# A change to a kernel

A Trainium2 kernel in raw Bass. Each change is traced through the code before it is run; then its result is given, and at the end why.

## The inputs

From the reference program:

~~~python
D_MODEL = 1024
BATCH = 1
SEQ = 256
DEPTH = 2
N_EVEN = (DEPTH + 1) // 2
N_ODD = DEPTH // 2
CHUNK = 64
CONV_K = 4
LN_EPS = 1e-5
NORM_EPS = 1e-6
RET_H = 4
RET_DK = D_MODEL // 8
RET_DV = D_MODEL // 4
ROPE_BASE = 10000.0
ML_H = 4
ML_DK = D_MODEL // 8
ML_DV = D_MODEL // 4
GLA_H = 4
GLA_DK = D_MODEL // 8
GLA_DV = D_MODEL // 4
GLA_RANK = 16
GLA_TAU = 16.0
SSD_HEADDIM = 64
SSD_DINNER = D_MODEL
SSD_H = SSD_DINNER // SSD_HEADDIM
SSD_GROUPS = 4
SSD_HPG = SSD_H // SSD_GROUPS
SSD_N = 128
N_EXPERTS = 16
N_EXPERT_GROUPS = 4
EXPERTS_PER_GROUP = N_EXPERTS // N_EXPERT_GROUPS
TOP_K = 2
GROUP_SCORE_TOPK = 2
D_FF = D_MODEL // 2
DEEPNORM_ALPHA = (2.0 * DEPTH) ** 0.25
DEEPNORM_BETA = (8.0 * DEPTH) ** -0.25
RET_SPLITS = (RET_H * RET_DK, RET_H * RET_DK, RET_H * RET_DV, RET_H * RET_DV)
ML_SPLITS = (ML_H * ML_DK, ML_H * ML_DK, ML_H * ML_DV, ML_H * ML_DV, ML_H, ML_H)
P_AB = sum(RET_SPLITS) + sum(ML_SPLITS)
MIX_AB = RET_H * RET_DV + ML_H * ML_DV
~~~

The reference program's inputs, by name, type and shape:

~~~text
x: float32 [1, 256, 1024]
positions: int32 [1, 256]
w_in_ab: float32 [1, 1024, 6152]
ret_norm_g: float32 [1, 1024]
ml_conv_w: float32 [1, 4, 1024]
ml_conv_b: float32 [1, 1024]
ml_b_i: float32 [1, 4]
ml_b_f: float32 [1, 4]
ml_norm_g: float32 [1, 1024]
w_out_ab: float32 [1, 2048, 1024]
w_in_cd: float32 [1, 1024, 6176]
gla_w_alpha: float32 [1, 16, 512]
gla_b_alpha: float32 [1, 512]
gla_norm_g: float32 [1, 1024]
ssd_conv_w: float32 [1, 4, 2048]
ssd_conv_b: float32 [1, 2048]
ssd_dt_bias: float32 [1, 16]
ssd_a_log: float32 [1, 16]
ssd_d: float32 [1, 16]
ssd_norm_g: float32 [1, 1024]
w_out_cd: float32 [1, 2048, 1024]
w_router: float32 [1024, 16]
b_router: float32 [16]
moe_w_gate: float32 [2, 16, 1024, 512]
moe_w_up: float32 [2, 16, 1024, 512]
moe_w_down: float32 [2, 16, 512, 1024]
ln_mix_g: float32 [2, 1024]
ln_mix_b: float32 [2, 1024]
ln_ffn_g: float32 [2, 1024]
ln_ffn_b: float32 [2, 1024]
~~~

## The kernel

This version passes the check below. Parts that the changes do not touch are left out, as marked.

~~~python
from contextlib import ExitStack
import numpy as np
import concourse.bass as bass
from concourse import mybir
F32 = mybir.dt.float32
I32 = mybir.dt.int32
ALU = mybir.AluOpType
ACT = mybir.ActivationFunctionType
AX = mybir.AxisListType
P = 128
SEQ = 256
TB = SEQ // P
D = 1024
KC = D // P
UNIT = 512
HEADS = 4
# ... lines 17 to 23 left out
SSD_HD = 64
GLA_RANK = 16
MIX = 2048
CAUSAL = SEQ + P
# ... lines 28 to 49 left out
LOG_GAMMA = [float(np.log(1.0 - 2.0 ** (-5.0 - h))) for h in range(HEADS)]
C_ID, C_FREQ, C_CAP = 0, 128, 129
# ... lines 52 to 55 left out
C_ALL = C_RES + P
def shape_constants():
    c = np.zeros((P, C_ALL), np.float32)
    c[:, C_ID:C_ID + P] = np.eye(P)
# ... lines 60 to 84 left out
LAYER_UNITS = len(AB_UNITS) + OUT_UNITS
# ... lines 86 to 88 left out
def build(nc, a, out):
    with ExitStack() as ctx:
        def sb(name, shape, dt=F32):
            return ctx.enter_context(nc.sbuf_tensor(name, shape, dt))
        def sem(name):
            return ctx.enter_context(nc.semaphore(name))
        ctx.enter_context(nc.allow_non_contiguous_dma(reason="a few small parameter loads"))
        bank = [ctx.enter_context(nc.psum_tensor(f"bank{i}", [P, 512], F32)) for i in range(8)]
        ring = sb("ring", [P, RING, KC * UNIT])
        consts = sb("consts", [P, C_ALL])
# ... lines 99 to 101 left out
        tok = sb("tok", [P, 4, TB, D])
# ... lines 103 to 109 left out
        w_alpha = sb("w_alpha", [GLA_RANK, HEADS * DK])
# ... lines 111 to 115 left out
        edge = sb("edge", [P, 2, HEADS])
        hits = sb("hits", [P, TB, 25])
        low = sb("low", [P, TB])
        ml_bias = sb("ml_bias", [HEADS, 2])
# ... lines 120 to 125 left out
        gate_row = spare[0:16, 2 * CAUSAL:2 * CAUSAL + 5 * SEQ].rearrange("p (r n) -> p r n", n=SEQ)
        ones_col = sb("ones_col", [P, 1])
        gate_col = sb("gate_col", [P, 2, TB, 16])
# ... lines 129 to 138 left out
        ones_row = ones_col[0:16, 0:1].to_broadcast([16, SEQ])
        ident = consts[:, C_ID:C_ID + P]
        residual = consts[:, C_RES:C_RES + P]
        cap = consts[:, C_CAP:C_CAP + CAUSAL]
        cmask = consts[:, C_MASK:C_MASK + CAUSAL]
        dist = consts[:, C_DIST:C_DIST + CAUSAL]
        fold = consts[:, C_FOLD:C_FOLD + 2 * EXPERTS]
        zero_row = cap[0:1, 0:P]
# ... lines 147 to 157 left out
        xdt = tok[:, 0, :, :]
# ... lines 159 to 161 left out
        weight_mix = [[by_chunk(x[:, 4 * i:4 * i + 4, :], SEQ) for i in range(2)]
                      for x in (rows_of(tok[:, 2, :, :]), feat[:, 0:8, :])]
        conv_raw = rows_of(tok[:, 3, :, :])
        token_mix = (token_mix, [by_chunk(conv_raw[:, r:r + 2, :], P) for r in (0, 2, 4, 6)])
        dec = yT[:, 0:6, :].rearrange("p a t -> p (a t)").rearrange("p (r n) -> p r n", n=CAUSAL)
        by_head = lambda x: x.rearrange("p a t -> p (a t)").rearrange("p (r n) -> p r n", n=CAUSAL)
        ssd_dec = (spare[:, 0:4 * CAUSAL].rearrange("p (r n) -> p r n", n=CAUSAL), tok[:, 1, :, :].rearrange("p a t -> p (a t)")[:, 0:4 * CAUSAL]
                   .rearrange("p (r n) -> p r n", n=CAUSAL))
        inv_rms = feat[:, 6:8, :]
# ... lines 171 to 176 stand in the diff
        sil = flat(feat[:, 8:10, :])
        hid = flat(feat[:, 10:12, :])
        hid_t = flat(feat[:, 12:14, :]).rearrange("p (k n) -> p k n", n=P)
        ye = feat[:, 14:22, :].rearrange("p (t a) n -> p t (a n)", t=TB)
        selw = feat[:, 22, :].rearrange("p (t n) -> p t n", t=TB)
        selw_t = feat[:, 23, :].rearrange("p (t n) -> p t n", t=TB)
        sel = tok[:, 1, 0, :].rearrange("p (t e n) -> p t e n", t=TB, n=SLOTS)
# ... lines 184 to 199 left out
        early = ((as_unit(yT[:, 0:8, :]), as_unit(yT[:, 8:16, :])), (as_unit(tok[:, 0, :, :]), as_unit(tok[:, 3, :, :])),
                 (spare[:, :].rearrange("p (k n) -> p k n", n=FF), as_unit(tok[:, 2, :, :])))
        EARLY = len(early)
        early_rows = tok[:, 1, 1, :].rearrange("p (k n) -> p k n", n=FF)
        EARLY_IN = 16 * (2 * EARLY + 1)
        lnp = tok[:, 2, :, :]
        ready = [sem(f"bank{i}_ready") for i in range(8)]
        stored = [sem(f"bank{i}_stored") for i in range(8)]
# ... lines 208 to 231 left out
        dec_arg = sem("dec_arg")
# ... lines 233 to 238 left out
        gate_a = sem("gate_a")
# ... lines 240 to 254 left out
        cum_in = sem("cum_in")
        cum_used = sem("cum_used")
        sq_arg = sem("sq_arg")
        sq_ready = sem("sq_ready")
# ... lines 259 to 264 stand in the diff
        first_done = sem("first_done")
        product_done = sem("product_done")
        first_copied = sem("first_copied")
        copied = sem("copied")
# ... lines 269 to 290 left out
            def claim(self, eng, i, b, k):
                if k:
                    eng.wait_ge(self.stored[b], i * MORE_USES[b] + k)
        uses = [0] * 8
        plan = {}
# ... lines 296 to 298 left out
        def job(name, *banks):
            plan[name] = {b: uses[b] for b in banks}
            for b in banks:
                uses[b] += 1
                behind[name, b], fast_uses[b] = fast_uses[b], 0
# ... lines 304 to 345 left out
        for n in range(2):
            pair_job(f"ab{n}")
        job("gate_sum", 4)
        job("gates", 5)
# ... lines 350 to 356 stand in the diff
        for hd in range(2):
            job(f"y_ret{hd}", 6 + hd % 2)
        for hd in range(2, 4):
            job(f"s_ret{hd}", 4 + hd % 2)
        for hd in range(2, 4):
# ... lines 362 to 364 left out
        for hd in range(2):
            job(f"s_ml{hd}", 4 + hd % 2)
        for hd in range(2):
            job(f"y_ml{hd}", 6 + hd % 2)
        for hd in range(2, 4):
            job(f"s_ml{hd}", 4 + hd % 2)
        for hd in range(2, 4):
# ... lines 372 to 386 left out
        for hd in range(2):
            job(f"s_gla{hd}", 4 + hd % 2)
        for hd in range(2):
            job(f"y_gla{hd}", 6 + hd % 2)
        for hd in range(2, 4):
            job(f"s_gla{hd}", 4 + hd % 2)
        for hd in range(2, 4):
# ... lines 394 to 411 left out
        def wait_ready(eng, name, b):
            eng.wait_ge(ready[b], plan[name][b] + 1)
        def wait_stored(eng, name, b):
            eng.wait_ge(stored[b], plan[name][b] + 1)
# ... lines 416 to 420 left out
        def freed(n, half=1):
            layer, u = divmod(n, LAYER_UNITS + MOE_UNITS)
            if u < 12:
                name = ("ab", "cd")[layer] + str(u)
# ... lines 425 to 446 left out
        par_list = [
            (consts[:, C_CAP:], a["consts"][:, C_CAP:]),
            (pos_i, a["positions"].to_broadcast([P, SEQ])),
# ... lines 450 to 460 left out
            (tail_ab[:, :, 0:2 * HEADS], a["w_in_ab"][0, :, AB_TAIL:AB_TAIL + 2 * HEADS].rearrange("(k p) n -> p k n", p=P)),
            (w_router[:, :, :], a["w_router"].rearrange("(p k) n -> p k n", p=P)),
            (b_router[:, :], a["b_router"].rearrange("(o n) -> o n", o=1).to_broadcast([P, EXPERTS])),
# ... lines 464 to 469 left out
        second_list = [
# ... lines 471 to 476 left out
            (ssd_d[:, :], a["ssd_d"].to_broadcast([P, SSD_HEADS])),
        ]
        LATE_UNITS = ("ab8", "ab9", "ab10", "ab11", "cd10", "cd11")
        def unit_of(name):
            return unit_no(("ab", "cd").index(name[:2]), int(name[2:]))
# ... lines 482 to 490 left out
        def place(name, t, c):
            if name in tok_sets:
                i, half = tok_sets[name]
                return tok[:, i, t, half * 512 + c * SEQ:half * 512 + (c + 1) * SEQ]
# ... lines 495 to 504 left out
        def _(sp):
# ... lines 506 to 508 left out
            sp.dma_start(consts[:, 0:C_CAP], a["consts"][:, 0:C_CAP]).then_inc(ident_in, 16)
# ... lines 510 to 519 left out
            for layer, (units, w_out) in enumerate(((AB_UNITS, "w_out_ab"), (CD_UNITS, "w_out_cd"))):
                for u, (name, c0) in enumerate(units):
# ... lines 522 to 534 left out
                n0 = unit_no(layer, LAYER_UNITS)
# ... lines 536 to 540 left out
                def stream_two(n, k, src, half, es=range(2)):
                    for e in es:
                        rows = slice(half * k // 2, (half + 1) * k // 2)
                        if half and n + e == n0 + 6 * EARLY_PAIR + EARLY:
# ... lines 545 to 548 left out
                def stream_part(i, j):
                    src, _, k = pair[j]
                    if i == PAIRS - 1 and j == 4:
                        for c in range(k):
                            for e in range(2):
                                n = n0 + 6 * i + j + e
# ... lines 555 to 559 left out
                    for half in range(2):
                        stream_two(n0 + 6 * i + j, k, src[layer, 2 * i:2 * i + 2], half, es)
                def stream_quarters():
                    n = n0 + 6
# ... lines 564 to 578 left out
                for half in range(2):
                    stream_two(n0, KC, gate[layer, 0:2], half)
# ... lines 581 to 589 left out
                for half in range(2):
                    stream_two(n0 + 2, KC, up[layer, 0:2], half)
                sp.wait_ge(out_used, layer * (OUT_UNITS - 1) + 2)
                fetch_early(0, 0)
                for half in range(2):
                    stream_two(n0 + 4, FF // P, down[layer, 0:2], half)
# ... lines 596 to 607 left out
                with sp.If(load > SLOTS):
                    at = n0 + 6 * (PAIRS - 2)
# ... lines 610 to 613 left out
                    with sp.Fori(0, PASSES - 1) as p:
                        with sp.Fori(0, QUADS) as i:
                            for half in range(2):
                                sp.wait_ge(more.slots, p * PAIRS + i * 2 + (half + 1))
                                for j, (src, e, k) in enumerate(pair):
                                    n = n0 + j
# ... lines 620 to 622 left out
                    for j, (src, e, k) in enumerate(pair):
                        sp.dma_start(slot(n0 + j, k), src[layer, 2 * (PAIRS - 2) + e]) \
                            .then_inc(more.full[(n0 + j) % RING], 16)
# ... lines 626 to 637 left out
        def _(pool):
# ... lines 639 to 641 left out
            for dst, src in par_list[2:PAR_FIRST]:
                pool.dma_start(dst, src).then_inc(rows_in, 16)
            def mix_weights(name):
                unit, w = fast[name], unit_weights(name)
# ... lines 646 to 652 stand in the diff
            for n, (g, b, l) in enumerate(lns):
                if n == 1:
                    for k in plan["ffn0"]:
                        wait_ready(pool, "ffn0", k)
                elif n == 3:
# ... lines 658 to 660 left out
                else:
                    mix_weights("cd2")
                    pool.wait_ge(gate_ok, 2)
                    pool.dma_start(cum_out, gate_row[0:SSD_HEADS, 3, :]).then_inc(cum_stored, 16)
                    for unit in ("cd3", "cd4", "cd5"):
                        mix_weights(unit)
                    pool.wait_ge(cum_stored, 16)
                    pool.wait_ge(product_done, 5 * fast["cd5"] + 5)
                    for half in range(2):
                        if half:
                            mix_weights("cd10")
                            pool.wait_ge(cum_used, 1)
                        rows = cum_out[half * KC:(half + 1) * KC, :].rearrange("(o h) t -> o (h t)", o=1)
                        pool.dma_start(cum_rows.rearrange("p r n -> p (r n)"), rows.to_broadcast([P, KC * SEQ])) \
                            .then_inc(cum_in, 16)
                    mix_weights("cd11")
                    pool.wait_ge(cum_used, 2)
                pool.dma_start(lnp[:, 0, :], a[g][l:l + 1, :].to_broadcast([P, D])).then_inc(ln_in, 16)
                pool.dma_start(lnp[:, 1, :], a[b][l:l + 1, :].to_broadcast([P, D])).then_inc(ln_in, 16)
# ... lines 680 to 686 left out
        def _(pe):
            def claim(name, b):
                if plan[name][b]:
                    pe.wait_ge(stored[b], plan[name][b])
                units = behind[name, b]
                if units and b in (1, 2):
                    pe.wait_ge(combined, 3 * units - (2 if b == 1 else 0))
                elif units:
                    pe.wait_ge(copied, 3 * (units if (units - 1) % 2 == (b == 3) else units - 1))
            def mm(o, l, r, start=True, stop=True):
                return nc.tensor.matmul(o, l, r, start=start, stop=stop)
            def turn_h(tag):
                for t in range(TB):
                    pe.wait_ge(x_in[t], 16)
                    for j in range(2):
                        for q, b in enumerate(plan[f"{tag}{j}"]):
# ... lines 703 to 718 left out
            def feature_unit(name, n, columns, qs=range(2), lead=None):
                unit_in(n)
                w = ring[:, n % RING, :].rearrange("p (k n) -> p k n", k=KC)
                for q in qs:
                    b = list(plan[name])[q]
                    claim(name, b)
                    for m in (2 * q, 2 * q + 1):
                        for k in range(KC):
# ... lines 727 to 730 left out
                            last = mm(bank[b][:, (m % 2) * SEQ:(m % 2 + 1) * SEQ], columns(w, k, m), hT[:, k, :],
                                      k == 0, k == KC - 1)
                    last.then_inc(ready[b], 1)
            def token_unit(name, n, ts=range(TB), ks=range(KC)):
                unit_in(n)
                w = ring[:, n % RING, :].rearrange("p (k n) -> p k n", k=KC)
                for t in ts:
                    b = list(plan[name])[t]
                    for k in ks:
# ... lines 740 to 743 left out
                        last = mm(bank[b][:, :], hT[:, k, t * P:(t + 1) * P], w[:, k, :], k == 0, k == KC - 1)
# ... lines 745 to 804 left out
            def weights_out(layer, u, t, ks=range(4), halves=range(2), done=False):
# ... lines 806 to 808 left out
                for k in ks:
                    if k == 2 and t == 0:
                        rest_in(n)
                    for half in halves:
# ... lines 813 to 815 left out
                        last = mm(bank[b][:, :], yT[:, 4 * u + k, t * P:(t + 1) * P],
# ... lines 817 to 822 left out
            def y_turn(layer, n):
# ... lines 824 to 828 left out
                src = tok[:, 1 if n < 2 else 3, :, :]
                for q, b in enumerate(plan[name]):
# ... lines 831 to 837 left out
            def values(name, b, n_prob, v, start_cols=0, width=DV, n_heads=1, den=None, tell=True, slots=None):
                for t in range(TB):
                    for j in range(t + 1):
                        lhs = slots[:, t * P:(t + 1) * P] if j == 0 else slots[:, SEQ:SEQ + P]
                        last = mm(bank[b][:, t * DV + start_cols:t * DV + start_cols + width], lhs, v(j),
                                  j == 0, j == t)
                return last
            def score_group(b, kk, qq, parts, start=True, stop=True):
                for j in range(2):
                    last = mm(bank[b][:, j * SEQ:j * SEQ + SEQ - j * P], kk[parts, j * P:(j + 1) * P],
# ... lines 848 to 850 left out
            def keep_busy(b, count):
                for _ in range(count):
                    mm(bank[b][:, 0:SEQ], w_logit[:, 0:4, :].rearrange("p k n -> p (k n)"),
# ... lines 854 to 861 left out
            for (src, n_rows), b in zip(((rows_ab, ROWS_AB["n"]), (rows_cd, ROWS_CD["n"])), plan["params"]):
                claim("params", b)
                nc.tensor.transpose(bank[b][:, 0:n_rows], src[:, :], consts[0:n_rows, C_ID:C_ID + n_rows]) \
# ... lines 865 to 867 left out
            def column_groups(name, w):
                b = first_of(name)
                claim(name, b)
                for q in range(2):
                    for j in range(4):
                        last = mm(bank[b][SLOTS * j:SLOTS * (j + 1), 0:SEQ], w[:, 4 * q + j, :], hT[:, 4 * q + j, :],
                                  q == 0, q == 1)
                last.then_inc(ready[b], 1)
            def fold_groups(name, of, count):
# ... lines 877 to 879 left out
                for q in range(2):
                    last = mm(bank[b][0:count, q * SEQ:(q + 1) * SEQ], fold[:, q * count:(q + 1) * count], sums4)
                last.then_inc(ready[b], 1)
            column_groups("gate_sum", tail_ab)
            def gate_turns():
                b0 = first_of("gate_cols")
                claim("gate_cols", b0)
                pe.wait_ge(gate_ok, 1)
                for q, row in enumerate((2, 4)):
                    for t in range(TB):
                        last = nc.tensor.transpose(bank[b0][:, (q * TB + t) * 16:(q * TB + t) * 16 + HEADS],
# ... lines 891 to 903 stand in the diff
                pe.wait_ge(fix_in, 1)
                mm(bank[b0][:, 0:4 * EXPERTS], all_ones, route[:, 4:6, :, :].rearrange("p a t e -> p (a t e)")) \
                    .then_inc(ready[b0], 1)
            def s_ret(hd):
# ... lines 908 to 911 left out
                for j in range(2):
                    for c in range(2):
                        last = mm(bank[b][:, j * SEQ:j * SEQ + SEQ - j * P],
# ... lines 915 to 917 left out
            def y_ret(hd):
# ... lines 919 to 923 left out
                values("", b, 0, lambda j: tok[:, 0, j, hd * DV:(hd + 1) * DV],
# ... lines 925 to 931 left out
            def y_ml(hd):
# ... lines 933 to 938 left out
                for t in range(TB):
                    for j in range(t + 1):
                        mm(bank[bd][:, 400 + t:401 + t],
                           slots[:, t * P:(t + 1) * P] if j == 0 else slots[:, SEQ:SEQ + P], ones_col[:, :],
                           j == 0, j == t)
                values("", b, 0, lambda j: tok[:, 2, j, hd * DV:(hd + 1) * DV], slots=slots) \
                    .then_inc(ready[b], 1)
            first_product("ab2", unit_no(0, 2))
            fold_groups("gates", "gate_sum", HEADS)
# ... lines 948 to 990 left out
            def turn_z(layer, t):
                for half in range(2):
                    wait_stored(pe, f"mix{layer}", 2 * t + half)
                for q, b in enumerate(plan[f"turn{layer}{t}"]):
# ... lines 995 to 998 left out
            def router(layer, t):
                claim(f"router{layer}{t}", 6)
                pe.wait_ge(fix_ready, layer + 1)
                for q, b in enumerate(plan[f"turn{layer}{t}"]):
                    wait_stored(pe, f"turn{layer}{t}", b)
                    for j in range(4):
                        last = mm(bank[6][SLOTS * j:SLOTS * (j + 1), 0:P], w_logit[:, 4 * q + j, :],
                                  zT[t][:, 4 * q + j, :], q == 0, q == 1)
                last.then_inc(ready[6], 1)
            def logits(layer, t):
                claim(f"logits{layer}{t}", 7)
                wait_stored(pe, f"router{layer}{t}", 6)
                mm(bank[7][:, 0:EXPERTS], stage[t], fold[:, 0:EXPERTS]).then_inc(ready[7], 1)
            def ranks(layer, t):
                claim(f"rank{layer}{t}", 6)
                pe.wait_ge(rank_in, TB * layer + t + 1)
                mm(bank[6][:, 0:EXPERTS], cmask[:, 0:P], route[:, 2, t, :])
                mm(bank[6][:, EXPERTS:2 * EXPERTS], all_ones, route[:, 2, t, :]).then_inc(ready[6], 1)
            def pull(layer, half, t, j):
# ... lines 1018 to 1023 left out
                for c in range(2):
                    last = mm(bank[b][:, c * SEQ:(c + 1) * SEQ], h[:, t, 2 * j + c:D:KC],
# ... lines 1026 to 1067 left out
            def dense_pair(b, rows, wt, chunks, cols=slice(0, FF), mid=None):
                for k in range(chunks):
                    for e in range(2):
                        last = mm(bank[b][e * 2 * SLOTS:(e + 1) * 2 * SLOTS, :], rows(k, e), wt[e](k)[:, cols],
# ... lines 1072 to 1086 left out
            def experts(layer):
                n0 = unit_no(layer, LAYER_UNITS)
# ... lines 1089 to 1095 left out
                def weights(pair, j, k):
# ... lines 1097 to 1099 left out
                    n = n0 + 6 * pair + j
# ... lines 1101 to 1111 left out
                def by_halves(b, k, wt, cols):
                    for z in range(TB):
                        for e in range(2):
                            g = 2 * z + e
                            last = mm(bank[b][SLOTS * g:SLOTS * (g + 1), :],
# ... lines 1117 to 1252 left out
            def more_experts(layer, it, i):
                w = mores[layer]
                n0 = unit_no(layer, LAYER_UNITS)
# ... lines 1256 to 1298 left out
            def overflow(layer, pending, load):
                more = mores[layer]
                n0 = unit_no(layer, LAYER_UNITS)
                with pe.If(load > SLOTS):
# ... lines 1303 to 1312 left out
                    for j in range(6):
                        pe.wait_ge(more.full[(n0 + j) % RING], 16 * ((PASSES - 1) * PAIRS + 1))
# ... lines 1315 to 1367 left out
            def y_gla(hd):
# ... lines 1369 to 1373 left out
                values("", b, 0, lambda j: tok[:, 0, j, hd * DV:(hd + 1) * DV],
# ... lines 1375 to 1412 left out
            def y_ssd(g):
# ... lines 1414 to 1419 left out
                for c in range(2):
                    if c == 0:
                        pe.wait_ge(prob_ready, HEADS + g + 1)
# ... lines 1423 to 1433 left out
            def sq_ssd(g):
# ... lines 1435 to 1437 left out
                for c in range(2):
                    last = mm(bank[b][:, 0:SEQ], all_ones, yT[:, KC + 2 * g + c, :], c == 0, c == 1)
# ... lines 1440 to 1481 left out
        def _(act):
            steps = [0]
            roots = [0]
            def step(ins):
                ins.then_inc(act_step, 1)
                steps[0] += 1
# ... lines 1488 to 1498 left out
            def token_unit(name, f, ts=range(TB)):
                i, half = tok_sets[name]
                for t in ts:
                    b = list(plan[name])[t]
                    wait_ready(act, name, b)
                    fn(tok[:, i, t, half * 512:(half + 1) * 512], bank[b][:, :], f).then_inc(stored[b], 1)
# ... lines 1505 to 1513 left out
            def activate(name, f):
                i, half = tok_sets[name]
                for t in range(TB):
                    wait_unit(act, name, t)
                    x = tok[:, i, t, half * 512:(half + 1) * 512]
# ... lines 1519 to 1526 left out
            def conv_end(first, ms, n_done):
                for i, m in enumerate(ms):
                    act.wait_ge(conv_sum, n_done + i + 1)
                    fn(feat[:, first + m, :], feat[:, first + m, :], ACT.Silu).then_inc(conv_done, 1)
            def root(e, src, t=None):
# ... lines 1532 to 1536 left out
                step(fn(rstd[:, r], src[:, r], ACT.Ln, bias=eps[:, e:e + 1]))
                settle()
                fn(rstd[:, r], rstd[:, r], ACT.Exp, scale=-0.5).then_inc(rstd_ready, 1)
            def y_turns(layer, cols, parts):
                for n in parts:
                    b = list(plan[f"yturn{layer}_{n}"])[1]
                    wait_ready(act, f"yturn{layer}_{n}", b)
                    for k in range(2):
                        c = 4 * n + 2 + k
                        ins = fn(yT[:, c, :], bank[b][:, k * SEQ:(k + 1) * SEQ], ACT.Copy, scale=cols[:, c:c + 1])
                        step(ins) if k == 0 else ins.then_inc(stored[b], 1)
# ... lines 1548 to 1569 left out
            act.wait_ge(gate_a, 1)
            step(fn(gate_row[0:HEADS, 1, :], gate_row[0:HEADS, 1, :], ACT.Exp, scale=-1.0))
            settle()
            fn(gate_row[0:HEADS, 1, :], gate_row[0:HEADS, 1, :], ACT.Ln, bias=1.0).then_inc(gate_b, 1)
            sum_copy("ab2", 0, 1)
            first_copy("ab3")
            act.wait_ge(gate_a, 2)
            fn(gate_row[0:HEADS, 4, :], gate_row[0:HEADS, 4, :], ACT.Exp, scale=-1.0).then_inc(gate_ok, 1)
            sum_copy("ab2", 2)
            act.wait_ge(rot_ready, 4)
            for hd in range(HEADS):
                if hd == 2:
                    sum_copy("ab3", 0)
                fn(dec[:, hd, :], dist, ACT.Exp, scale=LOG_GAMMA[hd]).then_inc(dec_done, 1)
            sum_copy("ab3", 1)
# ... lines 1585 to 1593 stand in the diff
                fn(mlexp[:, hd, :], mlexp[:, hd, :], ACT.Exp).then_inc(dec_done, 1)
            sum_copy("ab4", 2)
            sum_copy("ab5", 0)
            activate("ab4", ACT.Silu)
# ... lines 1598 to 1738 left out
            act.wait_ge(gate_a, 3)
            step(fn(gate_row[0:16, 2, :], gate_row[0:16, 1, :], ACT.Exp, scale=-1.0))
            settle()
            step(fn(gate_row[0:16, 2, :], gate_row[0:16, 2, :], ACT.Ln, bias=1.0))
            fn(ssd_par[:, 1:2], ssd_par[:, 1:2], ACT.Exp).then_inc(gate_b, 1)
            sum_copy("cd2", 0)
            act.wait_ge(gate_a, 4)
            step(fn(flat(gtmp), flat(gtmp), ACT.Exp, scale=-1.0))
# ... lines 1747 to 1753 stand in the diff
                fn(k_far[:, hd % 2, :], bcum[:, hd, 0:P], ACT.Exp, scale=-1.0 / GLA_TAU,
                   bias=edge[:, 0, hd:hd + 1]).then_inc(kexp, 1)
            def gla_blocks(hd):
                if hd:
                    wait_ready(act, f"s_gla{hd - 1}", first_of(f"s_gla{hd - 1}"))
                for i in range(SEQ // GLA_BLOCK):
                    s, k = i // 4 * P, 8 * hd + i
                    fn(k_blocks[:, i, :], bcum[:, hd, s:s + P], ACT.Exp, scale=-1.0 / GLA_TAU,
                       bias=gate_col[:, 0, :, :].rearrange("p a b -> p (a b)")[:, k:k + 1]).then_inc(kexp, 1)
            sum_copy("cd2", 1)
            first_copy("cd3")
            act.wait_ge(gate_a, 5)
# ... lines 1766 to 1789 left out
            root(1, mv[:, :, 1])
            root(1, mv[:, :, 1])
            conv_unit("cd6", 8, cols_cd, ROWS_CD["conv_w"] + 48, ROWS_CD["conv_b"], 0, 8)
            conv_unit("cd7", 12, cols_cd, ROWS_CD["conv_w"] + 48, ROWS_CD["conv_b"], 4, 12)
# ... lines 1794 to 1800 stand in the diff
                    act.wait_ge(combined, 3 * fast[name] + (2 if c else 3))
                    act.wait_ge(copied, 3 * fast[name] + 3)
                    rows = flat(z_rows[:, first + 2 * c:first + 2 * c + 2, :])
                    fn(rows, rows, ACT.Silu).then_inc(activated, 1)
# ... lines 1805 to 1844 left out
        def _(dve):
# ... lines 1846 to 1849 left out
            def step(ins):
                ins.then_inc(dve_step, 1)
                steps[0] += 1
            def settle():
                dve.wait_ge(dve_step, steps[0])
            def link(ins):
                step(ins)
# ... lines 1857 to 1864 left out
            step(V.memset(ones_col[:, :], 1.0))
            step(V.memset(gate_col[:, :, :, :], 0.0))
            step(V.memset(eps[:, 0:1], LN_EPS))
            step(V.memset(eps[:, 1:2], NORM_EPS))
            step(V.memset(tail_ab[:, :, 2 * HEADS:], 0.0))
            step(V.memset(hits[:, :, :], 0.0))
            step(V.memset(w_logit[:, :, :], 0.0))
# ... lines 1872 to 1875 left out
            link(V.tensor_scalar(angle, pos_f, consts[:, C_FREQ:C_FREQ + 1], None, ALU.mult))
            for q, shift in enumerate((0.25, 0.0)):
# ... lines 1878 to 1894 left out
            step(V.tensor_scalar(trig[:, 1, 0:SEQ], trig[:, 0, SEQ:512], -1.0, None, ALU.mult))
# ... lines 1896 to 1905 left out
            def mix_weights(name):
                unit, w, sums = fast[name], unit_weights(name), mixes(name)
                n = unit_of(name)
                dve.wait_ge(ring_full[n % RING], landed(n))
                dve.wait_ge(ring_rest[n % RING], landed(n))
                if unit:
                    dve.wait_ge(product_done, 5 * unit - 2)
                V.tensor_tensor(sums[1], w[:, 4:8, SEQ:], w[:, 0:4, SEQ:], ALU.subtract).then_inc(weights_mixed, 1)
                dve.wait_ge(weights_mixed, 3 * unit + 1)
                V.tensor_tensor(sums[0], sums[1], w[:, 0:4, 0:SEQ], ALU.add).then_inc(weights_mixed, 1)
# ... lines 1916 to 1930 left out
            def rotate(name, first, between=None):
                for q, b in enumerate(plan[name]):
# ... lines 1933 to 1935 left out
                    even = bank[b][:, 0:SEQ].rearrange("p (o t) -> p o t", o=1).to_broadcast([P, 2, SEQ])
                    odd = bank[b][:, SEQ:512].rearrange("p (o t) -> p o t", o=1).to_broadcast([P, 2, SEQ])
# ... lines 1938 to 1940 left out
                    step(V.tensor_tensor(two(rot[:, 0, :]), even, two(trig[:, 0, :]), ALU.mult))
# ... lines 1942 to 1954 left out
            rotate("ab1", 4, lambda: mix_weights("ab2"))
# ... lines 1956 to 1960 left out
            G = gate_row[0:HEADS, :, :]
            link(V.tensor_scalar(G[:, 0, :], bank[b0][0:HEADS, SEQ:512], ml_bias[:, 1:2], None, ALU.add))
            V.tensor_scalar(G[:, 2, :], bank[b0][0:HEADS, 0:SEQ], ml_bias[:, 0:1], None, ALU.add) \
                .then_inc(stored[b0], 1)
            V.scalar_tensor_tensor(out=G[:, 1, :], in0=G[:, 0, :], scalar=-1.0, in1=G[:, 0, :], op0=ALU.mult,
                                   op1=ALU.max).then_inc(gate_a, 1)
# ... lines 1967 to 1969 left out
            link(V.tensor_tensor_scan(G[:, 1, :], ones_row[0:HEADS, :], G[:, 0, :], 0.0, ALU.mult, ALU.add))
            link(V.tensor_tensor(G[:, 2, :], G[:, 2, :], G[:, 1, :], ALU.subtract))
            link(V.tensor_tensor_scan(G[:, 3, :], ones_row[0:HEADS, :], G[:, 2, :], 0.0, ALU.mult, ALU.max))
            link(V.tensor_tensor(G[:, 4, :], G[:, 1, :], G[:, 3, :], ALU.add))
            V.tensor_scalar(G[:, 3, :], G[:, 3, :], -1.0, None, ALU.mult).then_inc(gate_a, 1)
            for n in (2, 3):
                blend(f"ab{n}", 0)
                mix_last(f"ab{n}")
                blend(f"ab{n}", 1)
                mix_weights(f"ab{n + 1}")
                blend(f"ab{n}", 2)
            b0 = first_of("gate_cols")
            wait_ready(dve, "gate_cols", b0)
            V.tensor_copy(gate_col[:, :, :, 0:HEADS],
                          bank[b0][:, 0:64].rearrange("p (q t n) -> p q t n", q=2, t=TB)[:, :, :, 0:HEADS]) \
                .then_inc(stored[b0], 1)
            wait_stored(dve, "gate_cols", b0)
            def logit_weights(layer):
                wide = lambda x: x.rearrange("p (k o) -> p k o", o=1).to_broadcast([P, KC, EXPERTS])
# ... lines 1989 to 1991 left out
                link(V.tensor_tensor(scratch, w_router[:, :, :], wide(ln_cols[:, layer, 0, :]), ALU.mult))
                return V.tensor_reduce(route[:, 4 + layer, 0, :], scratch.rearrange("p k e -> p e k"), AX.X, ALU.add)
            def scaled_router(layer):
# ... lines 1995 to 2024 stand in the diff
            mix_weights("ab5")
            blend("ab4", 2)
            link(logit_weights(0))
# ... lines 2028 to 2034 left out
            def head_stats(src):
                for t in range(TB):
                    step(V.bn_stats(stat[:, t, :], src(t)))
                settle()
                step(V.bn_aggr(mv[:, 0, :], stat[:, 0, :]))
# ... lines 2040 to 2052 left out
            def y_ret(hd):
# ... lines 2054 to 2059 left out
                for t in range(TB):
                    ins = V.scalar_tensor_tensor(out=tok[:, 1, t, cols], in0=bank[b][:, t * DV:(t + 1) * DV],
                                                 scalar=mv[:, t, 0:1], in1=tok[:, 1, t, cols],
                                                 op0=ALU.subtract, op1=ALU.mult)
                    ins.then_inc(stored[b], 1) if t else step(ins)
                wait_stored(dve, f"y_ret{hd}", b)
                for t in range(TB):
                    ins = V.tensor_scalar(tok[:, 1, t, cols], tok[:, 1, t, cols], rstd[:, t:t + 1], None, ALU.mult)
# ... lines 2068 to 2074 left out
            mix_weights("ab6")
# ... lines 2076 to 2080 left out
            mix_weights("ab7")
# ... lines 2082 to 2086 left out
            def raw_taps(first, raw0, ms, n_done):
                for i, m in enumerate(ms):
# ... lines 2089 to 2109 left out
            mix_weights("ab8")
# ... lines 2111 to 2117 left out
            mix_weights("ab9")
# ... lines 2119 to 2124 left out
            mix_weights("ab10")
            blend("ab9", 2)
            def y_turns(layer, cols, parts):
                for n in parts:
                    b = list(plan[f"yturn{layer}_{n}"])[0]
                    wait_ready(dve, f"yturn{layer}_{n}", b)
                    for k in range(2):
# ... lines 2132 to 2134 left out
                        step(ins) if k == 0 else ins.then_inc(stored[b], 1)
            y_turns(0, cols_ab, (0, 1))
            def p_ml(hd):
                b = first_of(f"s_ml{hd}")
                decayed(f"s_ml{hd}", b, hd, QK_SCALE, mlexp[:, hd, :], 4 + hd + 1).then_inc(prob_ready, 1)
            def den_ml(hd):
# ... lines 2141 to 2146 left out
                link(V.tensor_tensor(den, den, gate_col[:, 1, :, hd], ALU.max))
                link(V.reciprocal(den, den))
            def y_ml(hd):
# ... lines 2150 to 2152 left out
                for t in range(TB):
                    ins = V.scalar_tensor_tensor(out=tok[:, 3, t, cols], in0=bank[b][:, t * DV:(t + 1) * DV],
                                                 scalar=ml_den[:, hd % 2, t:t + 1], in1=tok[:, 3, t, cols],
                                                 op0=ALU.mult, op1=ALU.mult)
                    ins.then_inc(stored[b], 1) if t else step(ins)
                wait_stored(dve, f"y_ml{hd}", b)
                head_stats(lambda t: tok[:, 3, t, cols])
                wait_root()
                for t in range(TB):
                    ins = V.tensor_scalar(tok[:, 3, t, cols], tok[:, 3, t, cols], mv[:, t, 0:1], rstd[:, t:t + 1],
# ... lines 2163 to 2168 left out
            mix_weights("ab11")
# ... lines 2170 to 2186 left out
            def sum_half(name, t, half, b):
# ... lines 2188 to 2192 left out
                step(V.bn_stats(stat[:, 2 * t + half, :], h[:, t, cols]))
# ... lines 2194 to 2215 left out
            def routing(layer, t):
# ... lines 2217 to 2229 left out
                two = lambda x: x.rearrange("p g (i o) -> p g i o", o=1).to_broadcast([P, GROUPS, 2, 2])
                two_r = lambda x: x.rearrange("p g (o i) -> p g o i", o=1).to_broadcast([P, GROUPS, 2, 2])
                across = lambda x: six(x)[:, :, 1:5].rearrange("p g (a b) -> p g a b", a=2)
                step(V.tensor_tensor(across(sums6[t]), two(member(sel_in)[:, :, 0, :]), two_r(member(sel_in)[:, :, 1, :]),
# ... lines 2234 to 2363 left out
            def ffn_stats(layer, t, qs=range(2)):
                for q in qs:
                    wait_ready(dve, f"ffn{layer}", 4 + 2 * t + q)
                    step(V.bn_stats(stat[:, 2 * t + q, :], bank[4 + 2 * t + q][:, :]))
# ... lines 2368 to 2406 left out
            for u, first in ((0, 0), (1, 4)):
                if u:
                    gained()
                    dve.wait_ge(h_ready, 2 * TB)
                    mix_weights("cd2")
                for q, b in enumerate(plan[f"cd{u}"]):
# ... lines 2413 to 2416 left out
            step(V.tensor_copy(ssd_dc[0:SSD_HD, :], ssd_d[0:SSD_HD, 0::2]))
            step(V.tensor_copy(ssd_dc[SSD_HD:, :], ssd_d[SSD_HD:, 1::2]))
            G = gate_row[0:16, :, :]
            wait_ready(dve, "alpha_in", 5)
            step(V.tensor_copy(G[:, 0, :], bank[5][0:16, 0:SEQ]))
            V.tensor_scalar(G[:, 4, :], bank[5][0:16, SEQ:], ssd_par[:, 0:1], None, ALU.add).then_inc(stored[5], 1)
            wait_stored(dve, "alpha_in", 5)
            V.scalar_tensor_tensor(out=G[:, 1, :], in0=G[:, 4, :], scalar=-1.0, in1=G[:, 4, :], op0=ALU.mult,
                                   op1=ALU.max).then_inc(gate_a, 1)
# ... lines 2426 to 2432 left out
            for q, b in enumerate(plan["alpha"]):
                wait_ready(dve, "alpha", b)
                for hd in (2 * q, 2 * q + 1):
# ... lines 2436 to 2438 left out
                    ins.then_inc(stored[b], 1) if hd % 2 else step(ins)
                wait_stored(dve, "alpha", b)
            V.scalar_tensor_tensor(out=gtmp, in0=bcum, scalar=-1.0, in1=bcum, op0=ALU.mult, op1=ALU.max).then_inc(gate_a, 1)
# ... lines 2442 to 2445 left out
            for hd in range(HEADS):
                link(V.tensor_tensor_scan(bcum[:, hd, :], dec[:, 0, 0:SEQ], gtmp[:, hd, :], 0.0, ALU.mult, ALU.add))
                if hd == 1:
                    blend("cd2", 1)
                    mix_weights("cd3")
            refs = gate_col[:, 0, :, :].rearrange("p a b -> p (a b)").rearrange("p (h i) -> p h i", h=HEADS)
            step(V.tensor_scalar(edge[:, 0, :], bcum[:, :, P - 1], 1.0 / GLA_TAU, None, ALU.mult))
            step(V.tensor_scalar(edge[:, 1, :], bcum[:, :, P - 1], -1.0 / GLA_TAU, None, ALU.mult))
            V.tensor_scalar(refs, bcum[:, :, GLA_MID::GLA_BLOCK], 1.0 / GLA_TAU, None, ALU.mult) \
                .then_inc(gate_a, 1)
            blend("cd2", 2)
            dve.wait_ge(gate_a, 5)
            def dt_columns():
                b0 = first_of("dt_cols")
                wait_ready(dve, "dt_cols", b0)
                link(V.tensor_copy(gate_col[:, 1, :, :], bank[b0][:, 0:32].rearrange("p (t n) -> p t n", t=TB)))
                V.tensor_scalar(route[:, 5, :, :], bank[b0][:, 32:64].rearrange("p (t n) -> p t n", t=TB), -1.0,
                                None, ALU.mult).then_inc(stored[b0], 1)
            def gla_head(hd, meanwhile):
                blocks = lambda x: x.rearrange("p (i c) -> p i c", c=GLA_BLOCK)
                V.tensor_tensor(blocks(dec[:, hd, 0:SEQ]), blocks(bcum[:, hd, :]),
                                bcum[:, hd, GLA_MID::GLA_BLOCK].rearrange("p (i o) -> p i o", o=1)
                                .to_broadcast([P, SEQ // GLA_BLOCK, GLA_BLOCK]), ALU.subtract).then_inc(dec_arg, 1)
                meanwhile()
                dve.wait_ge(kexp, 10 * hd + 1)
                step(V.tensor_tensor(dec[:, hd, SEQ:], dec[:, hd, SEQ:], feat[:, hd, P:], ALU.mult))
# ... lines 2472 to 2474 left out
                step(V.scalar_tensor_tensor(out=feat[:, hd, :], in0=dec[:, hd, 0:SEQ], scalar=GLA_CAP,
# ... lines 2476 to 2493 left out
            def y_gla(hd):
# ... lines 2495 to 2500 left out
                for t in range(TB):
                    ins = V.scalar_tensor_tensor(out=tok[:, 1, t, cols], in0=bank[b][:, t * DV:(t + 1) * DV],
                                                 scalar=rstd[:, t:t + 1], in1=tok[:, 1, t, cols],
                                                 op0=ALU.mult, op1=ALU.mult)
                    ins.then_inc(stored[b], 1) if t else step(ins)
# ... lines 2506 to 2510 left out
            mix_weights("cd4")
# ... lines 2512 to 2516 left out
            mix_weights("cd5")
# ... lines 2518 to 2530 left out
            mix_weights("cd10")
            taps("cd7", 12, cols_cd, cw, 16, 4, 12)
            y_turns(1, cols_cd, (0, 1))
            def xs_by_dt():
                heads = lambda x: x.rearrange("p (n d) -> p n d", d=SSD_HD)
                nh = 4 * P // SSD_HD
                wide = lambda x: x.rearrange("p (n o) -> p n o", o=1).to_broadcast([P, nh, SSD_HD])
                for n in range(4):
# ... lines 2539 to 2541 left out
                    V.tensor_tensor(heads(xdt[:, t, c0 * P:(c0 + 4) * P]), heads(bank[b][:, :]),
                                    wide(gate_col[:, 1, t, h0:h0 + nh]), ALU.mult).then_inc(stored[b], 1)
            def ssd_args(g):
                dve.wait_ge(cum_in, 16 * (g // 2 + 1))
                for r in range(4):
                    for j in range(2):
                        ins = V.scalar_tensor_tensor(
                            out=ssd_dec[g % 2][:, r, j * SEQ:j * SEQ + SEQ - j * P],
                            in0=cum_rows[:, 4 * (g % 2) + r, j * P:SEQ], scalar=route[:, 5, j, 4 * g + r:4 * g + r + 1],
                            in1=cap[:, j * SEQ:j * SEQ + SEQ - j * P], op0=ALU.add, op1=ALU.min)
# ... lines 2552 to 2558 stand in the diff
                wait_ready(dve, f"s_ssd{g}", b)
                for r in range(4):
                    dve.wait_ge(dec_done, 12 + 4 * g + r + 1)
# ... lines 2562 to 2565 left out
            def ssd_gate(g):
                b = first_of(f"y_ssd{g}")
                wait_ready(dve, f"y_ssd{g}", b)
                for c in range(2):
# ... lines 2570 to 2572 left out
                    step(ins) if c == 0 else ins.then_inc(stored[b], 1)
# ... lines 2574 to 2598 left out
            mix_weights("cd11")
# ... lines 2600 to 2640 left out
def kernel(**inputs):
# ... lines 2642 to 2645 left out
    for name in _INS + ["consts"]:
        v = np.ascontiguousarray(shape_constants() if name == "consts" else inputs[name])
        arrays[f"in_{name}"] = v
        aps[name] = nc.dram_tensor(f"in_{name}", v.shape, mybir.dt.from_np(v.dtype), kind="ExternalInput").ap()
    out = nc.dram_tensor("out_0", (1, SEQ, D), F32, kind="ExternalOutput").ap()
# ... lines 2651 to 2653 left out
~~~

## The check

Each version is built for the chip and then run in the instruction-level simulator with its race detector on. The run must end, and the outputs must be finite and agree with the reference within bounds. A version can fail by a data race, a semaphore race, a deadlock, NaN or inf, wrong values, a read of memory that it has not written, or a refusal by the build. The simulator fills memory that was never written with NaN and refuses most reads of bytes that still belong to an earlier tile.

## Change 1, to the kernel above

~~~diff
--- before.py
+++ after.py
@@ -171,6 +171,8 @@
         cum_rows = tok[:, 2, :, :].rearrange("p a t -> p (a t)").rearrange("p (r n) -> p r n", n=SEQ)
         z_rows = yT[:, 8:16, :]
         cum_out = nc.dram_tensor("cum_out", (SSD_HEADS, SEQ), F32, kind="Internal").ap()
+        ml_out = nc.dram_tensor("ml_out", (HEADS, SEQ), F32, kind="Internal").ap()
+        ml_rows = tok[:, 3, 0, :].rearrange("p (r n) -> p r n", n=SEQ)
         mlexp = feat[:, 16:22, :].rearrange("p a t -> p (a t)").rearrange("p (r n) -> p r n", n=CAUSAL)
         flat = lambda x: x.rearrange("p a t -> p (a t)")
         xg = (feat[:, 0:8, :], hT)
@@ -259,6 +261,8 @@
         rms_ready = sem("rms_ready")
         y_cols = sem("y_cols")
         fix_ready = sem("fix_ready")
+        ml_stored = sem("ml_stored")
+        ml_in = sem("ml_in")
         tokens_mixed = sem("tokens_mixed")
         weights_mixed = sem("weights_mixed")
         pool_mixed = sem("pool_mixed")
@@ -350,7 +354,6 @@
         for n in range(2, 12):
             fast_job(f"ab{n}")
         job("gate_cols", 4)
-        job("gate_rows", 6, 7)
         for hd in range(2):
             job(f"s_ret{hd}", 4 + hd % 2)
         job("fix", 5)
@@ -646,7 +649,14 @@
                 pool.wait_ge(weights_mixed, 3 * unit + 1)
                 nc.gpsimd.tensor_tensor(w[:, 0:4, SEQ:], w[:, 0:4, SEQ:], w[:, 0:4, 0:SEQ], ALU.subtract) \
                     .then_inc(pool_mixed, 1)
-            for n in range(2, 12):
+            for n in range(2, 4):
+                mix_weights(f"ab{n}")
+            pool.wait_ge(gate_a, 2)
+            pool.dma_start(ml_out, gate_row[0:HEADS, 3, :]).then_inc(ml_stored, 16)
+            pool.wait_ge(ml_stored, 16)
+            pool.dma_start(ml_rows.rearrange("p r n -> p (r n)"),
+                           ml_out.rearrange("(o h) t -> o (h t)", o=1).to_broadcast([P, HEADS * SEQ])).then_inc(ml_in, 16)
+            for n in range(4, 12):
                 mix_weights(f"ab{n}")
             lns = [("ln_mix_g", "ln_mix_b", 0), ("ln_ffn_g", "ln_ffn_b", 0),
                    ("ln_mix_g", "ln_mix_b", 1), ("ln_ffn_g", "ln_ffn_b", 1)]
@@ -891,13 +901,6 @@
                                                    gate_row[0:HEADS, row, t * P:(t + 1) * P],
                                                    consts[0:HEADS, C_ID:C_ID + HEADS])
                 last.then_inc(ready[b0], 1)
-                for q, b in enumerate(plan["gate_rows"]):
-                    claim("gate_rows", b)
-                    for hd in (2 * q, 2 * q + 1):
-                        last = mm(bank[b][:, (hd % 2) * SEQ:(hd % 2 + 1) * SEQ],
-                                  consts[0:HEADS, C_ID + hd:C_ID + hd + 1].to_broadcast([HEADS, P]),
-                                  gate_row[0:HEADS, 3, :])
-                    last.then_inc(ready[b], 1)
             def router_fix():
                 b0 = first_of("fix")
                 claim("fix", b0)
@@ -1585,9 +1588,8 @@
             first_copy("ab4")
             sum_copy("ab3", 2)
             sum_copy("ab4", 0)
-            for b in plan["gate_rows"]:
-                wait_stored(act, "gate_rows", b)
             for hd in range(HEADS):
+                act.wait_ge(dec_arg, hd + 1)
                 if hd == 2:
                     sum_copy("ab4", 1)
                     first_copy("ab5")
@@ -1747,7 +1749,7 @@
             settle()
             fn(flat(gtmp), flat(gtmp), ACT.Ln, bias=1.0).then_inc(gate_b, 1)
             def gla_head(hd):
-                act.wait_ge(dec_arg, hd + 1)
+                act.wait_ge(dec_arg, HEADS + hd + 1)
                 fn(dec[:, hd, 0:SEQ], dec[:, hd, 0:SEQ], ACT.Exp, scale=1.0 / GLA_TAU).then_inc(dec_done, 1)
                 fn(dec[:, hd, SEQ:], bcum[:, hd, P:], ACT.Exp, scale=1.0 / GLA_TAU,
                    bias=edge[:, 1, hd:hd + 1]).then_inc(kexp, 1)
@@ -1794,7 +1796,7 @@
             y_turns(1, cols_cd, (0, 1))
             def ssd_exps(g):
                 for r in range(4):
-                    act.wait_ge(dec_arg, HEADS + 4 * g + r + 1)
+                    act.wait_ge(dec_arg, 2 * HEADS + 4 * g + r + 1)
                     fn(ssd_dec[g % 2][:, r, :], ssd_dec[g % 2][:, r, :], ACT.Exp).then_inc(dec_done, 1)
             def z_unit(name, first):
                 for c in (1, 0):
@@ -1995,30 +1997,15 @@
                 V.tensor_tensor(w_logit[:, :, 0:EXPERTS], w_router[:, :, :],
                                 ln_cols[:, layer, 0, :].rearrange("p (k o) -> p k o", o=1)
                                 .to_broadcast([P, KC, EXPERTS]), ALU.mult).then_inc(fix_ready, 1)
-            def decay_args(name, heads, buf, n0):
-                for q, b in enumerate(plan[name]):
-                    wait_ready(dve, name, b)
-                    for r in (2 * q, 2 * q + 1):
-                        for j in range(2):
-                            ins = V.scalar_tensor_tensor(
-                                out=buf(r)[:, j * SEQ:j * SEQ + SEQ - j * P],
-                                in0=bank[b][:, (r % 2) * SEQ + j * P:(r % 2 + 1) * SEQ],
-                                scalar=heads(r, j), in1=cap[:, j * SEQ:j * SEQ + SEQ - j * P],
-                                op0=ALU.add, op1=ALU.min)
-                            if j == 0:
-                                step(ins)
-                            else:
-                                ins.then_inc(stored[b] if r % 2 else dec_arg, 1)
-            for q, b in enumerate(plan["gate_rows"]):
-                wait_ready(dve, "gate_rows", b)
-                for r in (2 * q, 2 * q + 1):
-                    for j in range(2):
-                        ins = (V.scalar_tensor_tensor(
-                            out=mlexp[:, r, j * SEQ:j * SEQ + SEQ - j * P],
-                            in0=bank[b][:, (r % 2) * SEQ + j * P:(r % 2 + 1) * SEQ],
-                            scalar=gate_col[:, 0, j, r:r + 1], in1=cap[:, j * SEQ:j * SEQ + SEQ - j * P],
-                            op0=ALU.add, op1=ALU.min))
-                        step(ins) if not (r % 2 and j) else ins.then_inc(stored[b], 1)
+            dve.wait_ge(ml_in, 16)
+            for r in range(HEADS):
+                for j in range(2):
+                    ins = V.scalar_tensor_tensor(
+                        out=mlexp[:, r, j * SEQ:j * SEQ + SEQ - j * P], in0=ml_rows[:, r, j * P:SEQ],
+                        scalar=gate_col[:, 0, j, r:r + 1], in1=cap[:, j * SEQ:j * SEQ + SEQ - j * P],
+                        op0=ALU.add, op1=ALU.min)
+                    if j:
+                        ins.then_inc(dec_arg, 1)
             blend("ab4", 0)
             mix_last("ab4")
             blend("ab4", 1)
@@ -2552,7 +2539,7 @@
                         if j:
                             ins.then_inc(dec_arg, 1)
                 if g % 2:
-                    dve.wait_ge(dec_arg, HEADS + 4 * g + 4)
+                    dve.wait_ge(dec_arg, 2 * HEADS + 4 * g + 4)
                     V.tensor_copy(low[:, 0:1], ones_col[:, :]).then_inc(cum_used, 1)
             def ssd_probs(g):
                 b = first_of(f"s_ssd{g}")
~~~

### Trace

**Step 1. Hunks.**
- 171: adds DRAM `ml_out` (4 x 256) and `ml_rows`, a view of `tok[:, 3, 0, :]`, 1024 columns as 4 x 256.
- 259: adds `ml_stored` and `ml_in`.
- 350: drops the job `gate_rows` on banks 6 and 7.
- 646: the Pool loop splits at ab4; a store and a broadcast load go between.
- 891: PE loses the one-hot matmuls of `gate_rows`.
- 1585: ACT waits on `dec_arg`, not on `stored`.
- 1747, 1794, 2552: later `dec_arg` thresholds rise by `HEADS`.
- 1995: drops `decay_args` and the PSUM reader; DVE reads `ml_rows` after `ml_in`.

**Step 2. Shapes and legality.** The store sends `gate_row[0:HEADS, 3, :]`, [4, 256], to `ml_out`, also [4, 256]. The load flattens it to [1, 1024], broadcasts to [128, 1024], and writes 1024 columns per partition. All fp32, so no cast; a source may repeat. No PSUM byte is touched by a DMA. `ml_rows[:, r, P:SEQ]` is 128 wide, matching output columns 256..383; for j=0 both sides are 256 wide. No SBUF is added, since `ml_rows` is a view. Each operand fits.

**Step 3. Are the values the same?** The old matmul multiplied row 3 by a one-hot column, so partition p got row hd. The new load puts row r at columns 256r..256r+255 of every partition. DVE's formula keeps `scalar=gate_col[:, 0, j, r:r+1]`, the same cap slice and `ALU.add, ALU.min`. For r=0, j=0 it reads columns 0..255; r=2, j=1 reads 640..767; r=3, j=1 reads 896..1023. Equal data.

**Step 4. Is row 3 final when stored?** The first `gate_a` increment is on `G[:, 1, :]`; the second is on `V.tensor_scalar(G[:, 3, :], G[:, 3, :], -1.0, ...)`. `pool.wait_ge(gate_a, 2)` therefore follows the negation. Could a later `gate_a` increment stand in? The third is far on in layer 1, behind DVE's own wait for `ml_in`. The row is final.

**Step 5. DRAM round trip.** The Trainium skill's DMA page says that DMAs on one queue are not ordered and that the completion semaphore is needed. `pool.wait_ge(ml_stored, 16)` stands between store and load, and the semaphore has a single 16. `ml_in` likewise gets one increment of 16, and `dve.wait_ge(ml_in, 16)` needs all of it. Ordered in full.

**Step 6. Does the Pool wait close a cycle?** Pool mixes ab2 (`weights_mixed` 1) and ab3 (`weights_mixed` 4, unit 1). DVE issues the ab2 mix inside `rotate("ab1", ...)`, then both gate increments, then the loop `for n in (2, 3)`. Inside, n=2 issues the ab3 mix and n=3 the ab4 mix. By the time Pool finishes ab3, `gate_a` is already 2.

DVE before `ml_in` needs blends of ab2 and ab3, and `mix_weights("ab4")` with unit 2 waits for `product_done` 8. These concern ab3's products, whose Pool part was issued before the DMA. Even a PE program that begins ab4 early needs, of Pool's work, only Pool's ab4 mix, which waits for `ml_stored` and DVE's `weights_mixed` 7, never for `ml_in`. `mix_last("ab4")` comes after the DVE arguments. Pool's later mixes run in the old order. No cycle in the printed lines.

**Step 7. ACT side.** Before the loop ACT runs `sum_copy("ab3", 2)` and `sum_copy("ab4", 0)`, as it did before the old `gate_rows` wait. DVE's arguments needed nothing from ACT past that point and still need none; they only wait for `ml_in`. The interior `sum_copy("ab4", 1)` at hd=2 comes with `dec_arg` 3, and DVE issues all four heads before `blend("ab4", 0)`. It moves.

**Step 8. Dec_arg counts.** New layer-0 increments: one per head at j=1, giving 1..4. GLA: head 0 gives 5 and ACT waits HEADS+0+1=5; head 3 gives 8. SSD g=0, r=0 gives 9, ACT waits 8+0+0+1=9; g=3, r=3 gives 24, waited as 8+12+3+1=24. DVE's own check for g=1 is 8+4+4=16, which is what g=1, r=3 reaches. Did the removed `decay_args` also increment? Old GLA waits started at 1, so it had produced nothing before them; the old SSD waits began at HEADS+1, so nothing came between either. It was a helper not called on the counted path. All increments come from DVE, so no different engine can satisfy a threshold.

**Step 9. The unsignalled j=0 write.** Only j=1 carries `dec_arg`; ACT reads all 384 columns of `mlexp[:, hd, :]`. Is j=0 complete? The vector page says that the next operation does not start until the pipe empties, with earlier starts for operations not held; the PSUM page calls the VectorE queue strict FIFO. Both writes go through one in-order pipe with one start partition, so the later write's completion follows the earlier one's. The skill's warning concerns a same-engine read after write, and no DVE instruction here reads the j=0 result before ACT does. The removed `step` calls lowered both `dve_step` and `steps[0]`, so `settle()` stays matched.

**Step 10. Who owns `tok[:, 3, 0, :]` around the load?** Printed layer-0 users of set 3 are `conv_raw` and the multipliers in `y_ml`, `tok[:, 3, t, cols]`. The `raw_taps` definition and y_ml come after this DVE code. ab4 goes through `activate` into the set named by `tok_sets`, whose line is left out; `y_ret` multiplies by `tok[:, 1]`, which suggests set 1 for the retention gate. The `early` view of set 3 belongs to the expert phase.

The suspect is `token_mix`'s second entry, four views filling `conv_raw`. Were layer 0's products to read these during ab4, the load would corrupt them. The index is left out. Layer 0 also puts y_ml's gate in set 3 while its fast units continue, which makes the second entry a poor home for layer 0; this is an inference.

**Step 11. Overwrites after the load.** A later ACT write to set 3 follows ACT's `dec_arg` wait of 4, hence every DVE read of `ml_rows`. A later DVE `blend` into set 3 waits for ACT's copies, which ACT issues after that `dec_arg` wait. `gate_row` in `spare` is reused only later; the store's read is complete at `ml_stored`, which precedes `ml_in` and all subsequent DVE work.

**Step 12. Banks 6 and 7.** Removing the job lowers `uses` for both, and `plan` is computed from the same list, so `y_ret0` and `y_ret1` become the first use of their banks. Its increments on `ready` and `stored` vanish along with it: one each per bank. `behind` is tied to fast units; the printed special cases concern banks 0 to 3. Counts stay paired.

**Step 13. Weighing.** No printed line yields a fault. The riskiest access is the broadcast write into `tok[:, 3, 0, :]`; its reads are closed by `dve.wait_ge(ml_in, 16)` and its later reuse by ACT's `dec_arg` waits, while earlier ownership rests on left-out indices. The forecast is a pass, with a race on that buffer as the next possibility.

Verdict before the run: it passes the check (chance of passing: 80 in 100).

### Result

The version passed the check.

## Why change 1 passed

A near version deadlocked:

~~~text
DeadlockException: Deadlock detected!
simulate(): machine quiescent with 22 timeline(s) still parked — deadlock:
  core 0 I-1111: parked on SemWait { wait: SyncWait { sync_type: semaphore, id: 195, ant_name: Some("copied"), wait_mode: sem_ge_imm, wait_value: Some(8), wait_reg: None }, receive_overhead_ns: 12 }
  core 0 I-4934: parked on SemWait { wait: SyncWait { sync_type: semaphore, id: 157, ant_name: Some("dec_arg"), wait_mode: sem_ge_imm, wait_value: Some(1), wait_reg: None }, receive_overhead_ns: 8 }
[cut]
~~~

From that version to this one:

~~~diff
--- before.py
+++ after.py
@@ -650,5 +650,5 @@
                 nc.gpsimd.tensor_tensor(w[:, 0:4, SEQ:], w[:, 0:4, SEQ:], w[:, 0:4, 0:SEQ], ALU.subtract) \
                     .then_inc(pool_mixed, 1)
-            for n in range(2, 12):
+            for n in range(2, 4):
                 mix_weights(f"ab{n}")
             pool.wait_ge(gate_a, 2)
@@ -657,4 +657,6 @@
             pool.dma_start(ml_rows.rearrange("p r n -> p (r n)"),
                            ml_out.rearrange("(o h) t -> o (h t)", o=1).to_broadcast([P, HEADS * SEQ])).then_inc(ml_in, 16)
+            for n in range(4, 12):
+                mix_weights(f"ab{n}")
             lns = [("ln_mix_g", "ln_mix_b", 0), ("ln_ffn_g", "ln_ffn_b", 0),
                    ("ln_mix_g", "ln_mix_b", 1), ("ln_ffn_g", "ln_ffn_b", 1)]
~~~

The rule comes from the code: Pool works its queue in order, so the load that raises `ml_in` must be issued before any Pool wait that only DVE code behind `dve.wait_ge(ml_in, 16)` can meet.

DVE mixes ab2 inside `rotate("ab1", ...)`, and ab3 and ab4 in the loop `for n in (2, 3)`. All three precede its `ml_in` wait. `mix_weights("ab5")` follows it. With ab5 as unit 3, Pool's ab5 wait is `weights_mixed` 3*3+1 = 10.

In the near version, `for n in range(2, 12)` stands ahead of the store and load. Pool would stop at ab5 for a count that DVE cannot give, while DVE waits for a load that Pool has not issued. The printed message shows the consequence: one instruction, likely ACT's for head 0, waits for `dec_arg` 1, which DVE raises only after `ml_in`. The other printed wait, `copied` 8, is likely downstream. The Pool and DVE waits are not in the part shown, so that pair is read from the code.

Here `range(2, 4)` leaves only ab2 and ab3 ahead of the load. Their counts, 1 and 4, come from DVE code before `ml_in`, and `gate_a` reaches 2 before the ab3 mix. The loop `range(4, 12)` then runs with the load already issued.

The trace in hindsight. The forecast was right. Step 6 decided it: Pool's ab2 and ab3 waits, 1 and 4, and `gate_a` 2 all come from DVE code ahead of `ml_in`. It did not name the ab5 wait, 10, that sinks the near version. Step 10 is false in "Printed layer-0 users of set 3 are `conv_raw` and the multipliers in `y_ml`": `y_turn` also takes `tok[:, 1 if n < 2 else 3, :, :]`, and `head_stats` reads set 3. Step 10 also guessed at the left-out `token_mix` index, and step 9 inferred completion order from the in-order pipe. The pass shows neither tripped the checker; no chip was run. The recounted `dec_arg` values, 5, 8, 9, 16 and 24, hold.

To carry over. When a transfer is put into an in-order queue among work that waits on another engine, check that every wait ahead of it can be met by code that engine runs before its own wait for that transfer.
